# A change to a kernel

A Trainium2 kernel in raw Bass. Each change is traced through the code before it is run; then its result is given, and at the end why.

## The inputs

From the reference program:

~~~python
D_MODEL = 2048
BATCH = 1
SEQ = 256
DEPTH = 1
DEC_BATCH = 1
DEC_SEQ = 256
PAST_LEN = 128
HEAD_DIM = 128
NA_HEADS = 8
GQA_Q_HEADS = 8
GQA_KV_HEADS = 2
GRID_W = 64
NA_ROWS_MAX = 8
NA_COLS = 16
NA_QCOL_BLOCK = 16
NA_KCOL_BLOCK = NA_QCOL_BLOCK + NA_COLS
Q_BLOCK = 128
ROPE_THETA = 10000.0
PLE_DIM = 256
D_FF = -(-8 * D_MODEL // (3 * 256)) * 256
RMS_EPS = 1e-6
NEG_INF = -1e30
NA_WIDTH = NA_HEADS * HEAD_DIM
GQA_Q_WIDTH = GQA_Q_HEADS * HEAD_DIM
GQA_KV_WIDTH = GQA_KV_HEADS * HEAD_DIM
IN_COLS = 3 * NA_WIDTH + GQA_Q_WIDTH + 2 * GQA_KV_WIDTH + 2 * D_MODEL
kernel_name = "hybrid_natten_gqa_sandwich_encoder"
_drawn_inputs = setup_inputs
def setup_inputs(seed: int = 0) -> dict:
    key = jax.random.key(seed)
    ks = jax.random.split(key, 24)
    f32 = jnp.float32
    def w(k, shape, fan_in):
        return jax.random.normal(k, shape, f32) * fan_in ** -0.5
    def gain(k, shape):
        return 1.0 + 0.1 * jax.random.normal(k, shape, f32)
    return {
        "x_prompt": jax.random.normal(ks[0], (BATCH, SEQ, D_MODEL), f32),
        "x_sample": jax.random.normal(ks[1], (DEC_BATCH, DEC_SEQ, D_MODEL), f32),
        "p_prompt": jax.random.normal(ks[2], (DEPTH, BATCH, SEQ, PLE_DIM), f32),
        "p_sample": jax.random.normal(ks[3], (DEPTH, DEC_BATCH, DEC_SEQ, PLE_DIM), f32),
        "g_pre_mix": gain(ks[4], (DEPTH, D_MODEL)),
        "w_in": w(ks[5], (DEPTH, D_MODEL, IN_COLS), D_MODEL),
        "rpb": 0.1 * jax.random.normal(ks[6], (DEPTH, NA_HEADS, 2 * NA_ROWS_MAX - 1, 2 * NA_COLS - 1), f32),
        "g_q": gain(ks[7], (DEPTH, HEAD_DIM)),
        "g_k": gain(ks[8], (DEPTH, HEAD_DIM)),
        "w_branch_a": w(ks[9], (DEPTH, NA_WIDTH, D_MODEL), NA_WIDTH),
        "w_branch_b": w(ks[10], (DEPTH, GQA_Q_WIDTH, D_MODEL), GQA_Q_WIDTH),
        "w_out": w(ks[11], (DEPTH, D_MODEL, D_MODEL), D_MODEL),
        "g_post_mix": gain(ks[12], (DEPTH, D_MODEL)),
        "g_pre_ffn": gain(ks[13], (DEPTH, D_MODEL)),
        "w_ffn_in": w(ks[14], (DEPTH, D_MODEL, 2 * D_FF), D_MODEL),
        "w_ffn_out": w(ks[15], (DEPTH, D_FF, D_MODEL), D_FF),
        "g_post_ffn": gain(ks[16], (DEPTH, D_MODEL)),
        "w_ple": w(ks[17], (DEPTH, PLE_DIM, D_MODEL), PLE_DIM),
        "w_ple_gate": w(ks[18], (DEPTH, D_MODEL, D_MODEL), D_MODEL),
        "g_ple": gain(ks[19], (DEPTH, D_MODEL)),
    }
def setup_inputs(seed=0):
    import zlib
    import numpy as np
    out = dict(_drawn_inputs(seed))
    spreads = {}
    factors = {}
    for name, (base, spread) in spreads.items():
        noise = np.random.default_rng([zlib.crc32(name.encode()), seed]).standard_normal(out[name].shape)
        drawn = base * np.exp(spread * noise) if base else spread * noise
        out[name] = __import__('jax').numpy.asarray(drawn.astype(out[name].dtype))
    for name, factor in factors.items():
        out[name] = (out[name] * factor).astype(out[name].dtype)
    return out
~~~

## The kernel

This version passes the check below. Parts that the changes do not touch are left out, as marked.

~~~python
from contextlib import ExitStack
import numpy as np
import concourse.bass as bass
from concourse import mybir
F32 = mybir.dt.float32
F32R = mybir.dt.float32r
ALU = mybir.AluOpType
ACT = mybir.ActivationFunctionType
AX_X = mybir.AxisListType.X
P = 128
T = 512
GROUPS = 2
S = T // GROUPS
TT = T // P
D = 2048
KT = D // P
DH = 128
HEADS = 8
KV = 2
PER_KV = HEADS // KV
GRID = 64
NA_COLS = 16
NA_ROWS_MAX = 8
DF = 5632
FT = DF // P
CH = 4
CHUNKS = FT // CH
PLE = 256
EPS = 1e-6
SCALE = DH ** -0.5
NEG = -1e30
HALF = 8
PADC = 128
E_ROWS = 6
C_QA, C_KA, C_VA = 0, HEADS * DH, 2 * HEADS * DH
C_QB = 3 * HEADS * DH
C_KB = C_QB + HEADS * DH
C_VB = C_KB + KV * DH
C_GA = C_VB + KV * DH
C_GB = C_GA + D
HEAD_UNITS = 8
GROUP_UNITS = 2 + PER_KV * HEAD_UNITS
N_BRANCH = KV * GROUP_UNITS
N_OUT = N_BRANCH + KT
N_EMBED_A = N_OUT + KT
N_FFN = N_EMBED_A + 1
IN_UNITS = 2 * CH
PRODUCTS = 7
PAIRS = FT - CH
H_SEVEN = 2 * (N_FFN + IN_UNITS)
N_FO = N_FFN + IN_UNITS + PRODUCTS * PAIRS // 2
SKIP = PRODUCTS * PAIRS // 2
FO_CHUNKS = ((0, 12), (12, 12), (24, 12), (36, 8))
N_EMBED_B = N_FO + FT
N_PLE = N_EMBED_B + 1
NORM_FFN_IN = 1 + KV * (1 + PER_KV)
MIX, FFN, PLE_N = range(3)
G_PRE, G_POST, G_FFN, G_PFFN, G_PLE = range(5)
B_SCORE, B_PT, B_NORM, B_MISC = 2, 4, 6, 7
FB = D // T
WIDE_BANKS = (4, 0, 4, 0)
IN_BANKS = (6, 7, 2, 3, 4, 5, 0, 1)
TURN_A_BANKS = (4, 5, 0, 1, 2, 3)
TURN_B_BANKS = (0, 1, 2, 3)
TURN_A_AFTER = (2, 2, 5, 6, 7, 8)
TURN_B_AFTER = (12, 12, 12, 12)
B_H_NORM = 5
D_BANKS = (6, 7) * 8
def plain(n):
    return n - SKIP if isinstance(n, int) and n >= N_FO else n
BLOCK_ENDS = tuple(plain(n) for n in (*(N_OUT + 4 * f + 3 for f in range(FB)), N_EMBED_B - 1,
                                      *(N_PLE + 4 * f + 3 for f in range(FB))))
def out_unit_list():
    return [(c, k0, kn, fb, kq) for c, (k0, kn) in enumerate(FO_CHUNKS) for fb in range(FB) for kq in range(kn // 4)]
OUT_LIST = out_unit_list()
LAG = 5
TURNS_AHEAD = 3
EMBED_BANKS = ((4, 0), (0, 4))
X_SQ_BY_ACT = 12
X_PARTS = ((0, 1), (1, 4), (4, 8), (8, 12), (12, 16))
BIAS_PARTS = HEADS * E_ROWS * GRID // T
PRODUCT_FROM = ((0, 0), (1, None), (3, 0), (0, 1), (2, 2), (4, None), (0, 3))
SUM_AT = {1: 1, 3: 2, 4: 3, 6: 4}
LAST_READ = (1, 5, 1, 3, 4, 6, 7)
# ... lines 85 to 108 left out
def build(nc, xT, x_tok, pT, gains, gain_rows, gains_qk, w_in, rpb, w_branch_a, w_branch_b, w_out, w_ffn_in, w_ffn_out,
          w_ple, w_ple_gate, rope_cos, rope_sin, rope_rot, flip, col_mask, ident, y):
    ctx = ExitStack()
    with ctx:
        KB = 1024
        R_X = 16512
        R_Q = R_X + 64 * KB
        R_O = R_Q + 64 * KB
        R_W = R_O + 32 * KB
        R_S = R_W + 40 * KB
        def at(name, off, shape, dt=F32):
            return nc.alloc_sbuf_tensor_at(name, shape, dt, offset=off)
# ... lines 121 to 222 left out
        bank = ctx.enter_context(nc.psum_tensor("bank", [P, 8, T], F32))
        gate_dram = nc.dram_tensor("gate_dram", [KT, 2, P, T], F32, kind="Internal")
        embed_dram = nc.dram_tensor("embed_dram", [2, P, TT, T], F32, kind="Internal")
        hid_dram = nc.dram_tensor("hid_dram", [FT, P, 2, T], F32, kind="Internal")
        resid_dram = nc.dram_tensor("resid_dram", [P, TT, FB, T], F32, kind="Internal")
        pad_dram = nc.dram_tensor("pad_dram", [HEADS * (2 * NA_ROWS_MAX - 1), PADC], F32, kind="Internal")
        def sem(name):
            return ctx.enter_context(nc.semaphore(name))
        def wait_block(engine, i, t):
            if t < TT - 1:
                engine.wait_ge(block_done, (TT - 1) * i + t + 1)
            else:
                engine.wait_ge(unit_done, BLOCK_ENDS[i] + 1)
# ... lines 236 to 334 left out
        nat_root = sem("nat_root")
        h_ready = sem("h_ready")
        turned_h = sem("turned_h")
        resid_hi_ready = sem("resid_hi_ready")
# ... lines 339 to 374 left out
        def _(sp):
            def fetch(n, half, src, shape=None):
                sp.wait_ge(lo_ready, 2 * n + half + 1)
                dst = w_raw[:, half] if shape is None else w_raw[:, half].rearrange("p s c -> p (s c)").rearrange(
                    "p (k c) -> p k c", k=shape)
                sp.dma_start(dst, src).then_inc(raw_landed[half], 16)
            def fetch_tall(n, view, col):
                for half in range(2):
                    fetch(n, half, view[:, half * HALF:(half + 1) * HALF, bass.ds(col, P)])
# ... lines 384 to 426 left out
            def fetch_wide(n, view, kq, fb):
                for half in range(2):
                    k = 4 * kq + 2 * half
                    fetch(n, half, view[:, k:k + 2, fb * T:(fb + 1) * T], 2)
            def spread_gain(i, dst):
                sp.dma_start(dst[:].rearrange("p f c -> p (f c)"), gain_rows[i:i + 1].to_broadcast([P, D])).then_inc(
                    gain_landed[i], 16)
# ... lines 434 to 443 left out
            def fetch_embed(n, first):
                for half in range(2):
                    fetch(n, half, wp_v[:, :, (first + 4 * half) * P:(first + 4 * half + 4) * P], 2)
            def fetch_in(n, f):
                for i in range(CH):
                    fetch_tall(n + 2 * i, wi_v, f * P + i * P)
                    fetch_tall(n + 2 * i + 1, wi_v, f * P + (DF + i * P))
            def fetch_out(j):
                _, k0, _, fb, kq = OUT_LIST[j]
                for half in range(2):
                    k = k0 + 4 * kq + 2 * half
                    fetch(N_FO + j, half, wf_v[:, k:k + 2, fb * T:(fb + 1) * T], 2)
            def fetch_hidden(c, first, end):
                k0 = FO_CHUNKS[c][0]
                for g in range(first, end):
                    last = k0 + 4 * g + 3
                    for slot in range(2):
                        sp.wait_ge(hid_stored[slot], 16 * ((last - slot) // 2 + 1))
                    dst = (hid_c, hid_d)[c % 2][:, 4 * g:4 * g + 4].bitcast(F32)
                    sp.dma_start(dst, hid_dram.ap()[k0 + 4 * g:k0 + 4 * g + 4].rearrange("k p a t -> p k a t")).then_inc(
                        hid_landed[3 * (c % 2) + g], 16)
            def fetch_four(p, q, kind, view_half, col):
                sp.dma_start(w_four[q % 2][kind], wi_v[:, view_half * HALF:(view_half + 1) * HALF, bass.ds(
                    col, P)]).then_inc(four_landed[q % 2][kind], 16)
            def fetch_pair(p, q, free):
                g_col, u_col = p * P + CH * P, p * P + (DF + CH * P)
                order = (0, 2, 3, 1) if q == 1 and free else (0, 2, 1, 3)
                for kind in order:
                    half, col, last_op = kind % 2, (g_col, g_col, u_col, u_col)[kind], (5, 5, 4, 6)[kind]
                    if free is None:
                        sp.wait_ge(lo_ready, p * PRODUCTS + (H_SEVEN + 3 + last_op - 2 * PRODUCTS))
                    else:
                        free(kind)
                    fetch_four(p, q, kind, half, col)
            fetch_embed(N_EMBED_A, 0)
            for i in range(CH):
                fetch_tall(N_FFN + 2 * i, wi_v, i * P)
                fetch_tall(N_FFN + 2 * i + 1, wi_v, DF + i * P)
                if i == 0:
                    sp.wait_ge(h_ready, TT * FB)
                    spread_gain(3, gain_in)
            def free_first(kind):
                sp.wait_ge(turned_d, 12)
            def free_second(kind):
                sp.wait_ge(nat_d, 4)
                if kind == 3:
                    sp.wait_ge(lo_ready, H_SEVEN + 2)
                if kind == 1:
                    sp.wait_ge(turned_d, 16)
# ... lines 493 to 535 left out
            sp.wait_ge(embed_stored, 32)
            sp.wait_ge(h_ready, TT * FB + 2 * TT)
            for f in range(2):
                sp.dma_start(sums_b[:, :, f], embed_dram.ap()[f]).then_inc(embed_landed, 16)
# ... lines 540 to 548 left out
            def root(q):
                pool.wait_ge(norm_var, q + 1)
                nc.gpsimd.tensor_tensor(rs[:], var[:], minus_half[:], ALU.pow).then_inc(norm_root, 1)
# ... lines 552 to 563 left out
            def root_t(which, t0, t1, count):
                pool.wait_ge(nat_var, count)
                nc.gpsimd.tensor_tensor(rs_t[:, which, t0:t1], var_t[:, which, t0:t1], minus_half[:, t0:t1],
                                        ALU.pow).then_inc(nat_root, 1)
# ... lines 568 to 573 left out
        def _(act):
            def split_hi(n, par, half, free=True):
                act.wait_ge(raw_landed[half], 16 * plain(n) + 16)
                nc.scalar.copy(w_hi[:, 2 * par + half], w_raw[:, half]).then_inc(hi_ready, 1)
            def next_hi(n, par):
                act.wait_ge(unit_done, plain(n) + 1)
                for half in range(2):
                    split_hi(n + 2, par, half)
# ... lines 582 to 589 left out
            def x_hi(k):
                for i, (first, _) in enumerate(X_PARTS):
                    if k == first:
                        act.wait_ge(x_landed[i], 16)
                nc.scalar.activation(act_hi[:, k], x_f[:, k], ACT.Identity,
                                     scale=g_t[:, G_PRE, k:k + 1]).then_inc(x_hi_ready, 1)
# ... lines 596 to 616 left out
            def head_norm_inputs(n, g):
                act.wait_ge(unit_read, n + 2)
                nc.scalar.activation(qk_sq[:], qk_raw[:], ACT.Square).then_inc(qk_sq_ready, 1)
                nc.scalar.activation(qk_hi[:], qk_raw[:], ACT.Identity,
                                     scale=gqk_t[:, g:g + 1]).then_inc(qk_hi_ready, 1)
            def rope_high(e, dst):
                act.wait_ge(rope_done, e + 1)
                nc.scalar.copy(dst[:], rope_c[:]).then_inc(rope_hi_ready, 1)
            def na_high(n, dst):
                act.wait_ge(unit_read, n + 2)
                nc.scalar.copy(dst[:], qkv_f[:]).then_inc(na_hi_ready, 1)
            def exps(ready, value, src, which, scale, done):
                act.wait_ge(ready, value)
                for t in range(TT):
                    ins = nc.scalar.activation(probs[:, t], src[:, t], ACT.Exp, bias=neg_top[:, which, t:t + 1],
                                               scale=scale, accum_out=psum_p[:, which, t:t + 1])
                    ins.then_inc(done, 1)
            def evacuate_pT(ready, value, done):
                act.wait_ge(ready, value)
                for g in range(GROUPS):
                    nc.scalar.copy(probs_T_hi[:, g].rearrange("p a b -> p (a b)"), bank[:, B_PT + g]).then_inc(done, 1)
            def store_gate(n, slot, m, which):
                act.wait_ge(unit_read, n + 2)
                act.dma_start(gate_dram.ap()[bass.ds(m, 1), which].rearrange("m p t -> p (m t)"),
                              gate_out[:, slot]).then_inc(gate_stored[slot], 16)
# ... lines 642 to 694 left out
            def square_sum(src, which, t, fb):
                if which or fb or t:
                    act.wait_ge(squared, (which * FB + fb) * TT + t)
                nc.scalar.activation(junk[:], src, ACT.Square,
                                     accum_out=ssq[:, which, t, fb:fb + 1]).then_inc(squared, 1)
            def square_banks(fb):
                for t in range(TT):
                    act.wait_ge(gained, TT * fb + t + 1)
                    square_sum(bank[:, WIDE_BANKS[fb] + t], MIX, t, fb)
            for fb in range(FB):
                for kq in range(4):
                    n = N_OUT + 4 * fb + kq
                    if kq == 3 and fb == FB - 1:
                        act.wait_ge(p_landed, 16)
                        nc.scalar.copy(p_hi[:], p_f[:]).then_inc(p_hi_ready, 1)
                        square_banks(fb)
                        next_hi(n, n % 2)
                    else:
                        next_hi(n, n % 2)
                        if kq == 3:
                            square_banks(fb)
            def embed_tile(which, part, t):
                nc.scalar.copy(embed[:, part, t], bank[:, EMBED_BANKS[which][part] + t]).then_inc(embed_read, 1)
            def embed_first(which):
                act.wait_ge(embed_half, which + 1)
                for t in range(TT):
                    embed_tile(which, 0, t)
            def high(which, k, banks):
                act.wait_ge(turned_h, which * KT + k + 1)
                src = bank[:, banks[k % len(banks)]]
                if which == 0:
                    nc.scalar.activation(act_hi[:, k], src, ACT.Identity,
                                         scale=g_t[:, G_FFN, k:k + 1]).then_inc(resid_hi_ready, 1)
                else:
                    nc.scalar.copy(act_hi[:, k], src).then_inc(resid_hi_ready, 1)
            def square_h(t):
                act.wait_ge(h_ready, TT * FB)
                if t:
                    act.wait_ge(h_squared, t)
                nc.scalar.activation(sums[:, 0].rearrange("p f c -> p (f c)"),
                                     resid[:, t].rearrange("p f c -> p (f c)"), ACT.Square,
                                     accum_out=ssq_h[:, t:t + 1]).then_inc(h_squared, 1)
            act.wait_ge(gained, TT * FB)
            embed_first(0)
            for k in range(KT):
                high(0, k, TURN_A_BANKS)
                if k == 1:
                    act.wait_ge(unit_done, N_EMBED_A + 1)
                    embed_tile(0, 1, 0)
                if k in (1, 2, 3):
                    embed_tile(0, 1, k)
                if k in (2, 5):
                    split_hi(N_EMBED_A + 2, N_EMBED_A % 2, k // 5)
                if k == 8:
                    act.wait_ge(h_ready, TT * FB)
                    for t in range(TT):
                        act.dma_start(resid_dram.ap()[:, t], resid[:, t]).then_inc(resid_stored, 16)
                if k in (11, 14):
                    square_h(k // 14)
            square_h(2)
            next_hi(N_FFN, N_FFN % 2)
            square_h(3)
            act.wait_ge(embed_read, 2 * TT)
            for f in range(2):
                act.dma_start(embed_dram.ap()[f], embed[:, f]).then_inc(embed_stored, 16)
            def store_hidden(f, slot):
                act.wait_ge(hid_lo_ready, f + 1)
                dst = hid_dram.ap()[f:f + 1] if isinstance(f, int) else hid_dram.ap()[bass.ds(f, 1)]
                act.dma_start(dst.rearrange("k p a t -> p (k a t)"),
                              hid_st[:, slot].rearrange("p a t -> p (a t)").bitcast(F32)).then_inc(hid_stored[slot], 16)
            def d_high(w):
                o, g = divmod(w, 4)
                act.wait_ge(turned_d, w + 1)
                if w == 0:
                    act.wait_ge(embed_stored, 32)
                if w == 6:
                    act.wait_ge(nat_gained, 4)
                dst = act_hi[:, 2 * g:2 * g + 2, S:] if o == 3 else (d1, t2, d2)[o][:, 2 * g:2 * g + 2, 0]
                nc.scalar.copy(dst, bank[:, D_BANKS[w]].rearrange("p (k t) -> p k t", k=2)).then_inc(d_hi_ready, 1)
            def product_high(p, q, j):
                par, (n_sum, kind) = q % 2, PRODUCT_FROM[j]
                if n_sum:
                    act.wait_ge(w_summed, p * 4 + n_sum)
                else:
                    act.wait_ge(four_landed[par][kind], p * 8 + (16 - 8 * par))
                src = w_sum if kind is None else w_four[par][kind]
                nc.scalar.copy(w_hi[:, (H_SEVEN + PRODUCTS * q + j) % 4], src).then_inc(hi_ready, 1)
            for i in range(CH):
                n = N_FFN + 2 * i
                par = n % 2
                if 0 < i < CH - 1:
                    next_hi(n, par)
                elif i:
                    act.wait_ge(unit_done, n + 1)
                    product_high(0, 0, 0)
                    product_high(0, 0, 1)
                if i == 0:
                    next_hi(n + 1, 1 - par)
                if i in (1, 2):
                    for w in range(8 * i - 8, 8 * i - 4):
                        d_high(w)
                act.wait_ge(ffn_read, i + 1)
                nc.scalar.activation(silu[:], silu[:], ACT.Silu).then_inc(silu_ready, 1)
                if i:
                    store_hidden(i - 1, (i - 1) % 2)
                    act.wait_ge(unit_done, n + 2)
                    if i < CH - 1:
                        split_hi(n + 3, 1 - par, 0)
                        split_hi(n + 3, 1 - par, 1)
                    else:
                        product_high(0, 0, 2)
                        product_high(0, 0, 3)
# ... lines 807 to 815 left out
            def seven(p0, first=False, last=False):
                for q in range(4):
                    p = p0 + q
                    f = p0 + (CH + q)
                    for j in range(PRODUCTS):
# ... lines 821 to 823 left out
                        q4, j4 = q + (j + 4) // PRODUCTS, (j + 4) % PRODUCTS
                        if not (last and q4 == 4):
                            product_high(p0 + q4, q4, j4)
                        else:
                            split_hi(N_FO + j4 // 2, (N_FO + j4 // 2) % 2, j4 % 2)
                        if first and q == 0 and j < 4:
                            d_high(12 + j)
                        if j == 3:
# ... lines 832 to 843 left out
            for j, (c, _, _, fb, kq) in enumerate(OUT_LIST):
                n = N_FO + j
                if c == len(FO_CHUNKS) - 1 and kq == 0 and fb:
                    for t in range(TT):
                        act.wait_ge(summed, TT * (fb - 1) + t + 1)
# ... lines 849 to 870 left out
            def sigmoid(fb, t):
                wait_block(act, FB + 1 + fb, t)
                if TT * fb + t >= 2:
                    act.wait_ge(gated_ready, TT * fb + t - 1)
                nc.scalar.activation(sig[:, t % 2], bank[:, WIDE_BANKS[fb] + t], ACT.Sigmoid).then_inc(sig_ready, 1)
            def square_gated(fb, t):
                act.wait_ge(gated_ready, TT * fb + t + 1)
                square_sum(gated[:, t % 2], PLE_N, t, fb)
# ... lines 879 to 890 left out
        def _(dve):
            def split_lo(n, par, half):
                dve.wait_ge(hi_ready, 2 * n + half + 1)
                nc.vector.tensor_tensor(w_lo[:, 2 * par + half], w_raw[:, half],
                                        w_hi[:, 2 * par + half].bitcast(F32), ALU.subtract).then_inc(lo_ready, 1)
            def next_lo(n, par):
                for half in range(2):
                    split_lo(n + 2, par, half)
            def mean_square(q, width, src_bank):
                dve.wait_ge(norm_summed, q + 1)
                nc.vector.tensor_scalar(var[:], bank[:, src_bank, 0:TT], 1.0 / width, EPS, ALU.mult,
                                        ALU.add).then_inc(norm_var, 1)
            def diagonal(q, first=False):
                dve.wait_ge(norm_root, q + 1)
                if not first:
                    dve.wait_ge(norm_spread, q)
                nc.vector.tensor_tensor(diag[:], ident_t[:].unsqueeze(1).to_broadcast([P, TT, P]),
                                        rs[:].unsqueeze(2).to_broadcast([P, TT, P]), ALU.mult).then_inc(norm_diag, 1)
            def evacuate(n, par, dst):
                dve.wait_ge(unit_done, n + 1)
                nc.vector.tensor_tensor(dst, bank[:, par], rstd[:], ALU.mult).then_inc(unit_read, 1)
# ... lines 912 to 915 left out
            def x_lo(k):
                dve.wait_ge(x_hi_ready, k + 1)
                nc.vector.scalar_tensor_tensor(act_lo[:, k], x_f[:, k], g_t[:, G_PRE, k:k + 1],
                                               act_hi[:, k].bitcast(F32), ALU.mult, ALU.subtract).then_inc(x_lo_ready, 1)
# ... lines 920 to 939 left out
            def bias_parts(first, end):
                dve.wait_ge(mask_landed, 32)
                for i in range(first, end):
                    dve.wait_ge(flipped, i + 1)
                    nc.vector.tensor_tensor(
                        bias[:].rearrange("p h e c -> p (h e) c")[:, 8 * i:8 * i + 8],
                        bank[:, B_SCORE + i % 4].rearrange("p (a c) -> p a c", c=GRID),
                        mask_t[:].unsqueeze(1).to_broadcast([P, 8, GRID]), ALU.add).then_inc(bias_read, 1)
# ... lines 948 to 955 left out
            def low_part(e, g):
                dve.wait_ge(qk_hi_ready, e + 1)
                nc.vector.scalar_tensor_tensor(qk_lo[:], qk_raw[:], gqk_t[:, g:g + 1], qk_hi[:].bitcast(F32),
                                               ALU.mult, ALU.subtract).then_inc(qk_lo_ready, 1)
            def na_low(value, hi, lo):
                dve.wait_ge(na_hi_ready, value)
                nc.vector.tensor_tensor(lo[:], qkv_f[:], hi[:].bitcast(F32), ALU.subtract).then_inc(na_lo_ready, 1)
# ... lines 963 to 976 left out
            def low_of_bank(hi_sem, value, lo, hi, b, done):
                dve.wait_ge(hi_sem, value)
                nc.vector.tensor_tensor(lo.rearrange("p a b -> p (a b)"), bank[:, b],
                                        hi.bitcast(F32).rearrange("p a b -> p (a b)"), ALU.subtract).then_inc(done, 1)
            def low_pT(hi_sem, hd, done):
                for g in range(GROUPS):
                    low_of_bank(hi_sem, hd * 2 + (g + 1), probs_T_lo[:, g], probs_T_hi[:, g], B_PT + g, done)
            def normalise(exp_sem, value, which, inv_sem, done):
                dve.wait_ge(exp_sem, value * TT)
                nc.vector.reciprocal(inv_p[:, which], psum_p[:, which]).then_inc(inv_sem, 1)
                dve.wait_ge(inv_sem, value)
                for t in range(TT):
                    nc.vector.tensor_scalar(probs[:, t], probs[:, t], inv_p[:, which, t:t + 1], None,
                                            ALU.mult).then_inc(done, 1)
            def head_low(k):
                dve.wait_ge(head_hi_ready, k + 1)
                nc.vector.tensor_tensor(head_lo[:, k], head_f[:, k], head_hi[:, k].bitcast(F32),
                                        ALU.subtract).then_inc(head_lo_ready, 1)
# ... lines 995 to 1092 left out
                    dve.wait_ge(mix_lo_ready, m + 1)
            def gain(src, which, t, fb, by):
                dst = sums if which == MIX else sums_b
                nc.vector.tensor_tensor(dst[:, t, fb], src, by[:, fb], ALU.mult).then_inc(gained, 1)
            def gain_banks(fb):
                for t in range(TT):
                    wait_block(dve, fb, t)
                    gain(bank[:, WIDE_BANKS[fb] + t], MIX, t, fb, gain_post)
            for fb in range(FB):
                for kq in range(4):
                    n = N_OUT + 4 * fb + kq
                    if kq == 3 and fb == FB - 1:
                        dve.wait_ge(p_hi_ready, 1)
                        nc.vector.tensor_tensor(p_lo[:], p_f[:], p_hi[:].bitcast(F32), ALU.subtract).then_inc(p_lo_ready, 1)
                        gain_banks(fb)
                    else:
                        next_lo(n, n % 2)
                        if kq == 3:
                            dve.wait_ge(gain_landed[MIX], 16)
                            gain_banks(fb)
            def keep_rstd(q, b, times):
                dve.wait_ge(norm_spread, q + 1)
                nc.vector.tensor_copy(rstd[:], bank[:, b]).then_inc(rstd_ready, 1)
                dve.wait_ge(rstd_ready, times)
            def token_var(which, t0, t1, squares, count):
                dve.wait_ge(squared, squares)
                nc.vector.tensor_reduce(ssq_t[:, which, t0:t1], ssq[:, which, t0:t1], AX_X, ALU.add).then_inc(nat_summed, 1)
                dve.wait_ge(nat_summed, count)
                if which == FFN:
                    dve.wait_ge(eps_ready, 1)
                    nc.vector.scalar_tensor_tensor(var_t[:, which, t0:t1], ssq_t[:, which, t0:t1], 1.0 / D,
                                                   eps_h[:, t0:t1], ALU.mult, ALU.add).then_inc(nat_var, 1)
                else:
                    nc.vector.tensor_scalar(var_t[:, which, t0:t1], ssq_t[:, which, t0:t1], 1.0 / D, EPS, ALU.mult,
                                            ALU.add).then_inc(nat_var, 1)
            def add_resid(which, t, fb, done):
                r, s = (resid, sums) if which == MIX else (resid_b, sums_b)
                nc.vector.scalar_tensor_tensor(r[:, t, fb], s[:, t, fb], rs_t[:, which, t:t + 1],
                                               r[:, t, fb], ALU.mult, ALU.add).then_inc(done, 1)
            def low(which, k, banks):
                dve.wait_ge(resid_hi_ready, which * KT + k + 1)
                src = bank[:, banks[k % len(banks)]]
                if which == 0:
                    nc.vector.scalar_tensor_tensor(act_lo[:, k], src, g_t[:, G_FFN, k:k + 1],
                                                   act_hi[:, k].bitcast(F32), ALU.mult,
                                                   ALU.subtract).then_inc(resid_lo_ready, 1)
                else:
                    nc.vector.tensor_tensor(act_lo[:, k], src, act_hi[:, k].bitcast(F32),
                                            ALU.subtract).then_inc(resid_lo_ready, 1)
            def residual(which, banks, splits):
                token_var(which, 0, TT, TT * FB * (which + 1), which + 1)
                dve.wait_ge(gained, TT * FB * (which + 1))
                dve.wait_ge(nat_root, which + 1)
                for i in range(2 * TT):
                    add_resid(which, i % TT, i // TT, h_ready)
                for k in range(KT):
                    low(which, k, banks)
                    if k < 2 * TT:
                        add_resid(which, k % TT, 2 + k // TT, h_ready)
                    if k in splits:
                        n, half = splits[k]
                        if half is None:
                            next_lo(n - 2, n % 2)
                        else:
                            split_lo(n, n % 2, half)
            dve.wait_ge(resid_landed, 16 * TT)
            next_lo(N_EMBED_A - 1, (N_EMBED_A - 1) % 2)
            residual(0, TURN_A_BANKS, {3: (N_EMBED_A + 2, 0), 6: (N_EMBED_A + 2, 1)})
            def quarter(th, kh):
                return resid[:, 2 * th:2 * th + 2, 2 * kh:2 * kh + 2].rearrange("p t f c -> p t (f c)")
            def gain_quarter(th, kh, count):
                dve.wait_ge(resid_stored, 16 * TT)
                dve.wait_ge(gain_landed[3], 16)
                dve.wait_ge(turned_h, KT)
                row = gain_in[:, 2 * kh:2 * kh + 2].rearrange("p f c -> p (f c)").unsqueeze(1).to_broadcast([P, 2, 2 * T])
                nc.vector.tensor_tensor(quarter(th, kh), quarter(th, kh), row, ALU.mult).then_inc(nat_gained, 1)
            next_lo(N_FFN, N_FFN % 2)
            dve.wait_ge(h_squared, TT)
            nc.vector.tensor_scalar(var[:], ssq_h[:], 1.0 / D, EPS, ALU.mult, ALU.add).then_inc(norm_var, 1)
            dve.wait_ge(norm_var, NORM_FFN_IN + 1)
            nc.vector.tensor_scalar(eps_h[:], var[:], EPS, None, ALU.mult).then_inc(eps_ready, 1)
            diagonal(NORM_FFN_IN)
            next_lo(N_FFN + 1, (N_FFN + 1) % 2)
            gain_quarter(0, 0, 1)
            keep_rstd(NORM_FFN_IN, B_H_NORM, 2)
            def product_low(p, q, j):
                par, (_, kind) = q % 2, PRODUCT_FROM[j]
                src = w_sum if kind is None else w_four[par][kind]
                slot = (H_SEVEN + PRODUCTS * q + j) % 4
                dve.wait_ge(hi_ready, p * PRODUCTS + (H_SEVEN + j + 1))
                nc.vector.tensor_tensor(w_lo[:, slot], src, w_hi[:, slot].bitcast(F32), ALU.subtract).then_inc(lo_ready, 1)
            def weight_sum(p, q, i):
                par = q % 2
                a11, a12, a21, a22 = w_four[par]
                landed = p * 8 + (16 - 8 * par)
                low_before = p * PRODUCTS + (H_SEVEN + 3)
                if i == 1:
                    dve.wait_ge(lo_ready, low_before - 2)
                    dve.wait_ge(four_landed[par][2], landed)
                    dve.wait_ge(four_landed[par][3], landed)
                    dst, x, y = w_sum, a21, a22
                elif i == 2:
                    dve.wait_ge(four_landed[par][0], landed)
                    dst, x, y = a21, a21, a11
                elif i == 3:
                    dve.wait_ge(lo_ready, low_before)
                    dve.wait_ge(w_summed, p * 4 + 2)
                    dst, x, y = a11, w_sum, a11
                else:
                    dve.wait_ge(lo_ready, low_before + 1)
                    dve.wait_ge(w_summed, p * 4 + 3)
                    dve.wait_ge(four_landed[par][1], landed)
# ... lines 1205 to 1221 left out
            def d_low(w):
                o, g = divmod(w, 4)
                dve.wait_ge(d_hi_ready, w + 1)
                if o == 3:
                    lo, hi = act_lo[:, 2 * g:2 * g + 2, S:], act_hi[:, 2 * g:2 * g + 2, S:]
                else:
                    lo, hi = ((d1, t2, d2)[o][:, 2 * g:2 * g + 2, part] for part in (1, 0))
                nc.vector.tensor_tensor(lo, bank[:, D_BANKS[w]].rearrange("p (k t) -> p k t", k=2),
                                        hi.bitcast(F32), ALU.subtract).then_inc(d_lo_ready, 1)
# ... lines 1231 to 1288 left out
            def seven(p0, first=False, last=False):
                for q in range(4):
                    p = p0 + q
                    f = p0 + (CH + q)
                    def product(j):
                        return bank[:, j, 0:S]
                    def combine(i, dst, x, y):
                        return nc.vector.tensor_tensor(dst, x, y, ALU.add).then_inc(combined, 1)
                    def combined_before(i):
                        dve.wait_ge(combined, p * PRODUCTS + i)
                    for j in range(PRODUCTS):
# ... lines 1300 to 1325 left out
                        q4, j4 = q + (j + 4) // PRODUCTS, (j + 4) % PRODUCTS
                        if not (last and q4 == 4):
                            product_low(p0 + q4, q4, j4)
                        else:
                            split_lo(N_FO + j4 // 2, (N_FO + j4 // 2) % 2, j4 % 2)
                        if first and q == 0 and j < 4:
                            d_low(12 + j)
                        if j == 1 and not (first and q == 0):
                            dve.wait_ge(hid_hi_ready, f)
                            nc.vector.tensor_tensor(hid_st[:, (q + 1) % 2, 1], gu[:].rearrange("p a t -> p (a t)"),
                                                    hid_st[:, (q + 1) % 2, 0].bitcast(F32),
                                                    ALU.subtract).then_inc(hid_lo_ready, 1)
                        if j in SUM_AT and not (last and q == 3):
                            weight_sum(p0 + (q + 1), q + 1, SUM_AT[j])
            seven(0, first=True)
# ... lines 1341 to 1346 left out
            def add_block(c, fb, t):
                src = bank[:, 4 * (fb % 2) + t]
                if c == 0:
                    return nc.vector.tensor_copy(sums_b[:, t, fb], src)
                return nc.vector.tensor_tensor(sums_b[:, t, fb], sums_b[:, t, fb], src, ALU.add)
            def gain_ffn_block(t, fb):
                dve.wait_ge(squared, TT * FB + TT * fb + t + 1)
                gain(sums_b[:, t, fb], FFN, t, fb, gain_ffn)
            for j, (c, _, kn, fb, kq) in enumerate(OUT_LIST):
                n = N_FO + j
                ends = kq == kn // 4 - 1
                if ends and c == len(FO_CHUNKS) - 1:
                    dve.wait_ge(gain_landed[FFN], 16)
                    for t in range(TT):
# ... lines 1361 to 1365 left out
                        add_block(c, fb, t).then_inc(summed, 1)
                        if fb == FB - 1 and t:
                            gain_ffn_block(t - 1, fb)
                    if fb < FB - 1:
# ... lines 1370 to 1394 left out
            def gate_block(fb, t):
                i = TT * fb + t
                dve.wait_ge(sig_ready, i + 1)
                if i >= 2:
                    dve.wait_ge(squared, 2 * TT * FB + i - 1)
                    dve.wait_ge(gained, 2 * TT * FB + i - 1)
                e = sums_b[:, t, fb] if fb < 2 else embed[:, fb - 2, t]
                nc.vector.tensor_tensor(gated[:, t % 2], sig[:, t % 2], e, ALU.mult).then_inc(gated_ready, 1)
                dve.wait_ge(gated_ready, i + 1)
                gain(gated[:, t % 2], PLE_N, t, fb, gain_ple)
            for fb in range(FB):
# ... lines 1406 to 1409 left out
                for t in range(TT):
                    gate_block(fb, t)
                    if fb == FB - 1 and t:
                        token_var(PLE_N, t - 1, t, 2 * TT * FB + TT * fb + t, 2 + t)
                    if fb == FB - 1 and t > 1:
                        dve.wait_ge(nat_root, 2 + t - 1)
                        for f in range(FB):
                            add_resid(PLE_N, t - 2, f, y_ready)
            token_var(PLE_N, TT - 1, TT, 3 * TT * FB, 2 + TT)
            dve.wait_ge(gained, 3 * TT * FB)
            for t in (TT - 2, TT - 1):
                dve.wait_ge(nat_root, 2 + t + 1)
                for f in range(FB):
                    add_resid(PLE_N, t, f, y_ready)
        @block.tensor
        def _(pe):
            def unit(n, par, terms, fillers=0, gate=None, hooks=None, free=True,
# ... lines 1427 to 1429 left out
                for idx, (b, hi, lo, start, stop) in enumerate(terms):
                    half, sub = divmod(idx, HALF)
                    slot = 2 * par + half
                    if hooks and idx in hooks:
                        hooks[idx]()
                    if sub == 0:
# ... lines 1436 to 1440 left out
                    last = nc.tensor.matmul(bank[:, b], w_lo[:, slot, sub], hi, start=False, stop=stop)
                    if half_sem is not None and idx == HALF - 1:
                        last.then_inc(half_sem, 1)
                last.then_inc(unit_done, 1)
            def tall(b):
                return [(b, act_hi[:, k], act_lo[:, k], k == 0, k == KT - 1) for k in range(KT)]
            def sum_tokens(src, b):
                for t in range(TT):
                    last = nc.tensor.matmul(bank[:, b, t:t + 1], src[:, t * P:(t + 1) * P], ones[:, 0:1],
                                            start=True, stop=True)
                last.then_inc(norm_summed, 1)
            def spread(q, b):
                pe.wait_ge(norm_diag, q + 1)
                nc.tensor.matmul(bank[:, b], ones[:], diag[:].rearrange("p a b -> p (a b)"), start=True,
                                 stop=True).then_inc(norm_spread, 1)
            def turn_values(src, b, done):
                for t in range(TT):
                    last = nc.tensor.transpose(bank[:, b, t * P:(t + 1) * P], src[:, t * P:(t + 1) * P], ident_t[:])
                last.then_inc(done, 1)
            def turn_probs(done):
                for g in range(GROUPS):
                    for kc in range(2):
                        for qi in range(2):
                            last = nc.tensor.transpose(bank[:, B_PT + g, kc * S + qi * P:kc * S + (qi + 1) * P],
                                                       probs[:, 2 * g + qi, kc * P:(kc + 1) * P], ident_t[:])
                last.then_inc(done, 1)
            def score(q_parts, k_parts, done):
                for g in range(GROUPS):
                    for qi in range(2):
                        t = 2 * g + qi
                        out = bank[:, B_SCORE + g, qi * S:(qi + 1) * S]
                        high, low = (q[:, t * P:(t + 1) * P] for q in q_parts)
                        keys_high, keys_low = (k[:, g * S:(g + 1) * S] for k in k_parts)
                        nc.tensor.matmul(out, high, keys_high, start=True, stop=False)
                        nc.tensor.matmul(out, high, keys_low, start=False, stop=False)
                        last = nc.tensor.matmul(out, low, keys_high, start=False, stop=True)
                last.then_inc(done, 1)
            def values(v_hi, v_lo, done):
                for g in range(GROUPS):
                    out = bank[:, B_MISC, g * S:(g + 1) * S]
                    for kc in range(2):
                        t = 2 * g + kc
                        nc.tensor.matmul(out, v_hi[:, t], probs_T_hi[:, g, kc], start=kc == 0, stop=False)
                        nc.tensor.matmul(out, v_hi[:, t], probs_T_lo[:, g, kc], start=False, stop=False)
                        last = nc.tensor.matmul(out, v_lo[:, t], probs_T_hi[:, g, kc], start=False, stop=kc == 1)
                last.then_inc(done, 1)
            def sum_and_rotate(e):
                pe.wait_ge(qk_sq_ready, e + 1)
                sum_tokens(qk_sq, B_NORM)
                pe.wait_ge(qk_lo_ready, e + 1)
                nc.tensor.matmul(bank[:, B_MISC], rot_t[:], qk_hi[:], start=True, stop=False)
                nc.tensor.matmul(bank[:, B_MISC], rot_t[:], qk_lo[:], start=False, stop=True).then_inc(qk_rotated, 1)
            def flip_bias(first, end):
                flat = bias_flipped[:].rearrange("p h e c -> p (h e c)")
                for i in range(first, end):
                    nc.tensor.matmul(bank[:, B_SCORE + i % 4], flip_t[:], flat[:, i * T:(i + 1) * T], start=True,
                                     stop=True).then_inc(flipped, 1)
            def sum_x():
                pe.wait_ge(ones_set, 2)
                pe.wait_ge(x_sq_added, 5)
                sum_tokens(sq_sum, B_NORM)
            def turn_group_values(j):
                pe.wait_ge(unit_read, j * GROUP_UNITS + 3)
                turn_values(qkv_f, B_PT, vb_turned)
            def head(j, r, first=False):
# ... lines 1506 to 1508 left out
                hd = r + j * PER_KV
                if first and j == 0:
                    unit(n, 0, tall(0), hooks={5: lambda: sum_and_rotate(e0), 13: lambda: spread(e0 + 1, B_NORM)})
                    pe.wait_ge(bias_read, 4)
# ... lines 1513 to 1563 left out
            def branch(slot):
                return [(2 * slot + k // HEADS, head_hi[:, k], head_lo[:, k], k % HEADS == 0,
                         k % HEADS == HEADS - 1) for k in range(KT)]
            def first_branch(k):
                pe.wait_ge(head_lo_ready, k + 1)
                if k == HEADS:
                    pe.wait_ge(unit_read, N_BRANCH + 1)
# ... lines 1571 to 1575 left out
            def wide_matmuls(b, hi, lo, slot, sub, start, stop):
                high = w_hi[:, slot].rearrange("p s c -> p (s c)")[:, sub * T:(sub + 1) * T]
                low = w_lo[:, slot].rearrange("p s c -> p (s c)")[:, sub * T:(sub + 1) * T]
                nc.tensor.matmul(bank[:, b], hi, high, start=start, stop=False)
                nc.tensor.matmul(bank[:, b], hi, low, start=False, stop=False)
                return nc.tensor.matmul(bank[:, b], lo, high, start=False, stop=stop)
            def tokens(src, k, t):
                return src[:, k, t * P:(t + 1) * P]
            def end_block(last, t):
                last.then_inc(block_done if t < TT - 1 else unit_done, 1)
            def wide_unit(n, base, kq, gate=None, before=None, free=None):
                par = n % 2
                if kq < 3 or gate:
                    for i in range(4):
# ... lines 1590 to 1596 left out
                        for t in range(TT):
                            if free and k == 0:
                                free(t)
                            last = wide_matmuls(base + t, tokens(act_hi, k, t), tokens(act_lo, k, t), 2 * par + i // 2,
                                                i % 2, k == 0, k == KT - 1)
                            if k == KT - 1:
                                end_block(last, t)
                    if kq < 3:
                        last.then_inc(unit_done, 1)
                else:
                    pe.wait_ge(lo_ready, 2 * n + 4)
                    for t in range(TT):
                        for i in range(4):
                            k = 4 * kq + i
                            last = wide_matmuls(base + t, tokens(act_hi, k, t), tokens(act_lo, k, t), 2 * par + i // 2,
                                                i % 2, False, k == KT - 1)
                        end_block(last, t)
            for fb in range(FB):
                if fb == 1:
                    pe.wait_ge(unit_read, N_OUT + 1)
                if fb > 1:
                    pe.wait_ge(squared, TT * (fb - 1))
                for kq in range(4):
                    wide_unit(N_OUT + 4 * fb + kq, WIDE_BANKS[fb], kq,
                              gate=(lambda k: pe.wait_ge(mix_lo_ready, k + 1)) if fb == 0 else None)
            def embed_unit(n, halves, turns):
                for half, (base, free) in enumerate(halves):
                    pe.wait_ge(lo_ready, 2 * n + half + 3)
                    free()
                    for k in range(2):
                        for t in range(TT):
                            if half and TT * k + t in turns:
                                turns[TT * k + t]()
                            last = wide_matmuls(base + t, tokens(p_hi, k, t), tokens(p_lo, k, t), 2 * (n % 2) + half, k,
                                                k == 0, k == 1)
                    last.then_inc(unit_done if half else embed_half, 1)
            def turn(which, k, banks, embedded):
                pe.wait_ge(h_ready, TT * FB * which + TT * (k // 4) + TT)
                if k >= len(banks):
                    pe.wait_ge(resid_lo_ready, which * KT + k - len(banks) + 1)
                else:
                    pe.wait_ge(embed_read, embedded[k])
                for t in range(TT):
                    last = nc.tensor.transpose(bank[:, banks[k % len(banks)], t * P:(t + 1) * P],
                                               (resid, resid_b)[which][:, t, k // 4, (k % 4) * P:(k % 4 + 1) * P], ident_t[:])
                last.then_inc(turned_h, 1)
            def banks_read(count):
                pe.wait_ge(squared, count)
            pe.wait_ge(p_lo_ready, 1)
            embed_unit(N_EMBED_A, ((4, lambda: banks_read(3 * TT)), (0, lambda: banks_read(4 * TT))),
                       {6: lambda: turn(0, 0, TURN_A_BANKS, TURN_A_AFTER), 7: lambda: turn(0, 1, TURN_A_BANKS, TURN_A_AFTER)})
            def pair(n, banks):
                turned = 2
                for k in range(KT + LAG):
                    while turned < KT and turned <= k + (1 if k < 2 else TURNS_AHEAD):
                        turn(0, turned, TURN_A_BANKS, TURN_A_AFTER)
                        turned += 1
                    for u, idx in ((0, k), (1, k - LAG)):
                        if not 0 <= idx < KT:
                            continue
                        half, sub = divmod(idx, HALF)
                        slot = 2 * ((n + u) % 2) + half
                        b = banks[u]
                        if sub == 0:
                            pe.wait_ge(lo_ready, 2 * (n + u) + half + 3)
                        if u == 0:
                            pe.wait_ge(resid_lo_ready, k + 1)
                        nc.tensor.matmul(bank[:, b], w_hi[:, slot, sub], act_hi[:, idx], start=idx == 0, stop=False)
                        nc.tensor.matmul(bank[:, b], w_hi[:, slot, sub], act_lo[:, idx], start=False, stop=False)
                        last = nc.tensor.matmul(bank[:, b], w_lo[:, slot, sub], act_hi[:, idx], start=False,
                                                stop=idx == KT - 1)
                        if idx == KT - 1:
                            last.then_inc(unit_done, 1)
            pair(N_FFN, IN_BANKS)
            def turn_d(w):
                o, g = divmod(w, 4)
                th, kh = ((0, 0), (1, 1), (1, 0), (0, 1))[o]
                pe.wait_ge(nat_d, (1, 3, 2, 4)[o])
                if w > 1:
                    pe.wait_ge(d_lo_ready, w - 1)
                if w < 2:
                    pe.wait_ge(hid_ready, 1)
                for kk in range(2):
                    k = 2 * g + kk
                    for tt in range(2):
                        col = kk * S + tt * P
                        last = nc.tensor.transpose(bank[:, D_BANKS[w], col:col + P],
                                                   resid[:, 2 * th + tt, 2 * kh + k // 4, (k % 4) * P:(k % 4 + 1) * P],
                                                   ident_t[:])
                last.then_inc(turned_d, 1)
            def turning(first, at):
                return {idx: (lambda w=first + i: turn_d(w)) for i, idx in enumerate(at)}
            unit(N_FFN + 2, (N_FFN + 2) % 2, tall(IN_BANKS[2]), free=False,
                 hooks={HALF: lambda: spread(NORM_FFN_IN, B_H_NORM)})
            unit(N_FFN + 3, (N_FFN + 3) % 2, tall(IN_BANKS[3]), free=False, hooks=turning(0, (6, 9, 12, 15)))
            unit(N_FFN + 4, (N_FFN + 4) % 2, tall(IN_BANKS[4]), free=False, hooks=turning(4, (5, 8, 11, 14)))
            pe.wait_ge(rstd_ready, 2)
            unit(N_FFN + 5, (N_FFN + 5) % 2, tall(IN_BANKS[5]), free=False, hooks=turning(8, (3, 6, 9, 12)))
            unit(N_FFN + 6, (N_FFN + 6) % 2, tall(IN_BANKS[6]), free=False)
            unit(N_FFN + 7, (N_FFN + 7) % 2, tall(IN_BANKS[7]), free=False)
            def moving(j, k):
                if j in (1, 2, 4):
                    tile = {1: d1, 2: t2, 4: d2}[j]
                    return tile[:, k, 0], tile[:, k, 1]
                kk, ts = {0: (k, slice(0, S)), 3: (HALF + k, slice(0, S)), 5: (HALF + k, slice(S, T)),
                          6: (k, slice(S, T))}[j]
                return act_hi[:, kk, ts], act_lo[:, kk, ts]
            def seven(p0, first=False):
                for q in range(4):
                    p = p0 + q
                    for j in range(PRODUCTS):
                        if first and q == 0:
                            if 0 < j < 5:
                                turn_d(11 + j)
# ... lines 1711 to 1746 left out
                def product(i, t):
                    k = 4 * kq + i
                    return wide_matmuls(base + t, tokens(src[:, :, 0], k, t), tokens(src[:, :, 1], k, t),
                                        2 * par + i // 2, i % 2, k == 0, k == kn - 1)
# ... lines 1751 to 1767 left out
            def turn_ahead(k):
                if k + ahead < KT:
                    turn(1, k + ahead, TURN_B_BANKS, TURN_B_AFTER)
# ... lines 1771 to 1780 left out
def kernel(x_prompt, x_sample, p_prompt, p_sample, g_pre_mix, w_in, rpb, g_q, g_k, w_branch_a, w_branch_b,
# ... lines 1782 to 1784 left out
    def lay(a):
        return np.ascontiguousarray(a)
    def column(g):
        return np.asarray(g)[0].reshape(KT, P).T
# ... lines 1789 to 1807 left out
    aps = {name: nc.dram_tensor(name, a.shape, mybir.dt.from_np(a.dtype), kind="ExternalInput").ap()
           for name, a in feeds.items()}
    aps["y"] = nc.dram_tensor("y", (T, D), F32, kind="ExternalOutput").ap()
# ... lines 1811 to 1814 left out
~~~

## The check

Each version is built for the chip and then run in the instruction-level simulator with its race detector on. The run must end, and the outputs must be finite and agree with the reference within bounds. A version can fail by a data race, a semaphore race, a deadlock, NaN or inf, wrong values, a read of memory that it has not written, or a refusal by the build. The simulator fills memory that was never written with NaN and refuses most reads of bytes that still belong to an earlier tile.

## Change 1, to the kernel above

~~~diff
--- before.py
+++ after.py
@@ -745,12 +745,12 @@
                     embed_tile(0, 1, k)
                 if k in (2, 5):
                     split_hi(N_EMBED_A + 2, N_EMBED_A % 2, k // 5)
-                if k == 8:
+                if k == 10:
                     act.wait_ge(h_ready, TT * FB)
                     for t in range(TT):
                         act.dma_start(resid_dram.ap()[:, t], resid[:, t]).then_inc(resid_stored, 16)
-                if k in (11, 14):
-                    square_h(k // 14)
+                if k in (12, 15):
+                    square_h(k // 15)
             square_h(2)
             next_hi(N_FFN, N_FFN % 2)
             square_h(3)
@@ -1143,12 +1143,14 @@
                 token_var(which, 0, TT, TT * FB * (which + 1), which + 1)
                 dve.wait_ge(gained, TT * FB * (which + 1))
                 dve.wait_ge(nat_root, which + 1)
-                for i in range(2 * TT):
+                early = 6
+                for i in range(early):
                     add_resid(which, i % TT, i // TT, h_ready)
                 for k in range(KT):
                     low(which, k, banks)
-                    if k < 2 * TT:
-                        add_resid(which, k % TT, 2 + k // TT, h_ready)
+                    i = early + k
+                    if i < FB * TT:
+                        add_resid(which, i % TT, i // TT, h_ready)
                     if k in splits:
                         n, half = splits[k]
                         if half is None:
@@ -1648,7 +1650,7 @@
             def pair(n, banks):
                 turned = 2
                 for k in range(KT + LAG):
-                    while turned < KT and turned <= k + (1 if k < 2 else TURNS_AHEAD):
+                    while turned < KT and turned <= k + (1 if k < 4 else TURNS_AHEAD):
                         turn(0, turned, TURN_A_BANKS, TURN_A_AFTER)
                         turned += 1
                     for u, idx in ((0, k), (1, k - LAG)):
~~~

### Trace

1. The hunks in order.
   - ACT: the store of `resid` to `resid_dram` moves from after `high(0, 8)` to after `high(0, 10)`. `square_h(0)` and `square_h(1)` move from k = 11, 14 to k = 12, 15. Touched: `resid`, `sums[:, 0]`, `ssq_h`, `resid_stored`, `h_squared`.
   - DVE: `residual` runs 6 residual adds instead of 8 before its first `low`, then one add after each of ten `low` calls instead of eight. This serves both `which` 0 and 1. Touched: `resid`/`resid_b`, `sums`/`sums_b`, `h_ready`.
   - PE: in `pair`, the turn limit is k + 1 for k < 4 instead of k < 2. Touched: turn banks (4, 5, 0, 1, 2, 3), `turned_h`.

2. Index coverage of the adds. The old order was i = 0..7 as (i % 4, i // 4), then (k % 4, 2 + k // 4), which is i = 8 + k. The new order is i = 0..5, then i = 6 + k while i < 16, so k = 0..9 gives i = 6..15. The sequence of (t, fb) is identical with 16 increments per call. A given value of `h_ready` therefore names the same finished tiles: 4 means fb 0, 8 means fb 0 and 1, 12 and 16 likewise. Only the time of arrival moves: 8 comes after `low(1)`, 12 after `low(5)`, 16 after `low(9)`.

3. ACT slices. `k // 15` gives 0 for k = 12 and 1 for k = 15, so `square_h(0)` and `square_h(1)` still run once each, followed by `square_h(2)` and `square_h(3)`. `act.wait_ge(h_squared, t)` orders the rewriting of `sums[:, 0]`.

4. Can `turn` now wait for an add that sits behind a `low` needing that turn? `turn` waits `h_ready >= 16*which + 4*(k//4) + 4`. By hand for `which` = 0:
   - Turns 0 and 1 sit inside `embed_unit` and need 4; six adds precede any `low`.
   - pair k = 0: the limit is 1, no turn. The matmul needs `resid_lo_ready` 1, served by turn 0.
   - k = 1: turn 2 (4). k = 2: turn 3 (4).
   - k = 3: turn 4 needs 8, which follows `low(1)`; `low(1)` needs turn 1, already issued.
   - k = 4: limit 7, turns 5, 6, 7 need 8. Turn 6 needs `resid_lo_ready` 1 and turn 7 needs 2.
   - k = 5: turn 8 needs 12, after `low(5)`; turn 5 was issued at k = 4.
   - k = 9: turn 12 needs 16, after `low(9)`; turn 9 was issued at k = 6.
   - k = 12: turn 15, the last.
   
   Every matmul idx k finds turn k already issued. No cycle appears between PE and DVE here.

5. The ACT link in that chain. `high(0, 9)` must run for `low(9)`, and the new `act.wait_ge(h_ready, TT * FB)` follows `high(0, 10)`. Value 16 needs `low(9)`, hence `high(0, 9)`, which is earlier on ACT. At the old place, after k = 8, ACT would have waited for 16 before issuing `high(0, 9)`; the move removes that cycle. `high(0, 10)` itself needs turn 10, at pair k = 7, which needs only 12 and `resid_lo_ready` 5.

6. `embed_read` gates against the new turn timing. `TURN_A_AFTER` = (2, 2, 5, 6, 7, 8). `embed_first(0)` gives 4. After `high(0, 1)` ACT waits for `unit_done` of `N_EMBED_A` and reads tiles 0 and 1, giving 6; after `high(0, 2)` it is 7, after `high(0, 3)` 8. Turn 4 (bank 2) needs 7 and turn 5 (bank 3) needs 8; turn 3 is issued at k = 2, so `high(0, 3)` can proceed before turn 5. Banks 0..3 are overwritten only after their embedding tile has been read.

7. Bank reuse. Turn k ≥ 6 waits for `low(k - 6)`, and `low` waits for the matching `high`, so both readers of the bank are finished. The pair accumulates in banks 6 and 7, apart from the six turn banks. No bank conflict arises from the shift.

8. Splits for `which` = 0. `split_lo(N_EMBED_A + 2, 0)` follows `low(3)` and half 1 follows `low(6)`. ACT issues the highs at k = 2 and 5. The weights of `N_FFN + 1` are fetched by SP before its `sp.wait_ge(h_ready, TT * FB)`, since that wait is at the end of the i == 0 trip. The second unit of `pair` starts at k = 5 for half 0 and k = 13 for half 1, both after those splits. Later fetches (`N_FFN + 2`) wait for 16, which step 4 shows is reached.

9. Does a later add collide with `square_h` writing `sums[:, 0]`, or with the store reading `resid`? Both sit behind `h_ready` 16, which counts all adds. `gain_quarter`, which rewrites `resid`, waits for `resid_stored` 16·TT and `turned_h` KT and comes after `h_squared` TT on DVE. The later store only delays it. Likewise `gain_in` is loaded only after 16.

10. Could `act_hi`/`act_lo` overwrite sums that are now read later? The output projection reads `act_hi` and `act_lo` while `gain_banks` fills `sums`, so these are live together and must be disjoint. The DVE instructions interleaved have no common output: `low` writes `act_lo[:, k]`, an add writes one `resid` block.

11. The second use, `which` = 1. SP has `sp.wait_ge(h_ready, TT * FB + 2 * TT)`, value 24, before loading the embedding into `sums_b[:, :, f]` for f = 0, 1. By step 2, 24 still means i = 0..7 done, so fb 0 and 1 of `sums_b` have been read: no overwrite race. It now comes after `low(1, 1)`, so it needs turns 0 and 1 and their `high`. Turn 4 needs 24 after `low(1)`, turn 8 needs 28 after `low(5)`, turn 12 needs 32 after `low(9)`. With turns in increasing order each has its prerequisite issued earlier.

12. Does that wait on SP hold back a weight that DVE or PE needs before 24? A split at key 0 in `residual(1, ...)` whose weight is fetched behind the SP wait, or fewer than two turns ahead of such a weight, would close a cycle. The call's split table, `ahead` and the fetches around the wait are in omitted lines. A split at key 1 or later comes after the add i = 7 and would be harmless. Nothing printed closes such a cycle, so this stays a residual risk rather than a finding.

13. Weighing. Values keep their order and every reader keeps a wait naming the right tiles. The riskiest new dependence is `h_ready` arriving behind `low`; for the first residual it is closed by `if k == 10:` and by turns 5 and 9 preceding turns 8 and 12. For the second, the SP wait at 24 is sound as to data, with an unseen chance of a deadlock. The forecast is a pass.

Verdict before the run: it passes the check (chance of passing: 80 in 100).

### Result

The version passed the check. It also gave the right result on a Trainium2 chip.

## Why change 1 passed

A near version deadlocked:

~~~text
DeadlockException: Deadlock detected!
simulate(): machine quiescent with 23 timeline(s) still parked — deadlock:
  core 0 I-1278: parked on SemWait { wait: SyncWait { sync_type: semaphore, id: 130, ant_name: Some("norm_var"), wait_mode: sem_ge_imm, wait_value: Some(12), wait_reg: None }, receive_overhead_ns: 35 }
  core 0 I-2024: parked on SemWait { wait: SyncWait { sync_type: semaphore, id: 217, ant_name: Some("h_ready"), wait_mode: sem_ge_imm, wait_value: Some(16), wait_reg: None }, receive_overhead_ns: 4 }
[cut]
~~~

From that version to this one:

~~~diff
--- before.py
+++ after.py
@@ -746,10 +746,10 @@
                 if k in (2, 5):
                     split_hi(N_EMBED_A + 2, N_EMBED_A % 2, k // 5)
-                if k == 8:
+                if k == 10:
                     act.wait_ge(h_ready, TT * FB)
                     for t in range(TT):
                         act.dma_start(resid_dram.ap()[:, t], resid[:, t]).then_inc(resid_stored, 16)
-                if k in (11, 14):
-                    square_h(k // 14)
+                if k in (12, 15):
+                    square_h(k // 15)
             square_h(2)
             next_hi(N_FFN, N_FFN % 2)
~~~

The version holds because each wait for all 16 residual adds now comes late enough on ACT. DVE issues add i = 15 only at k = 9, after `low(which, 9, banks)`, and that `low` waits `resid_hi_ready >= which * KT + k + 1`, which is 10 for the first residual. The increment to 10 comes from `high(0, 9, ...)` on ACT. With `if k == 10:` ACT issues `high` 9 and 10 before `act.wait_ge(h_ready, TT * FB)`, so 16 can be reached.

The near version kept `if k == 8:`. There ACT waits for 16 before issuing `high(0, 9)`, while `h_ready` stops at 15, the count after `low` 8. The message agrees: I-2024 is parked on `h_ready` 16. It does not name the engine. PE's turn 12 and SP also wait for 16, so that line is only likely to be ACT's. I-1278, parked on `norm_var` 12, is likely Pool's `root`. DVE issues that increment after `dve.wait_ge(h_squared, TT)`, which depends on the `square_h` calls behind ACT's wait.

In the original kernel `if k == 8:` was safe because the last add followed `low` 7. The rule comes from the code: an in-order engine must not wait for a count whose last increment needs its own later instruction.

The trace in hindsight. The forecast was right. Step 5 decided it: it derived the cycle at k = 8 and the reason that k = 10 removes it, and the near version's message agrees. Step 12 rested on left-out lines (the second call's split table, `ahead` and the fetches around SP's wait for 24). The passing run settles that no deadlock arises there in the simulator, and the chip run gave the right result. Step 10 inferred that `act_hi`, `act_lo` and `sums` are disjoint without their printed addresses; the pass of the check's race detector supports it.

To carry over. When producer steps of a counted semaphore are moved later into a pipelined loop, find the iteration that makes the last increment and check that every engine waiting for the full count has already issued its own part of that iteration.
